# A change to a kernel

A Trainium2 kernel in Tile for eight cores. Each change is traced through the code before it is run; then its result is given, and at the end why.

## The inputs

From the reference program:

~~~python
D_MODEL = 1024
BATCH = 1
SEQ = 1024
DEPTH = 1
CHUNK = 64
EPS = 1e-6
CONV_CH = D_MODEL
CONV_WIDTH = 31
SGU_CH = D_MODEL
SGU_GROUPS = 8
SGU_GROUP_CH = SGU_CH // SGU_GROUPS
SGU_BLOCK = 128
IN_WIDTH = 2 * CONV_CH + 2 * SGU_CH + 2 * D_MODEL
PEER_HEADS = 8
PEER_N_KEYS = 128
PEER_N_EXPERTS = PEER_N_KEYS * PEER_N_KEYS
PEER_TOPK = 16
PEER_D_KEY = 256
PEER_D_HALF = PEER_D_KEY // 2
PEER_TOKEN_BLOCK = 128
kernel_name = "hybrid_conv_sgu_peer_adaln_block"
_drawn_inputs = setup_float32
def setup_float32(seed: int = 0) -> dict:
    key = jax.random.key(0)
    ks = jax.random.split(key, 24)
    f32 = jnp.float32
    L, D = DEPTH, D_MODEL
    def nrm(k, shape, scale):
        return jax.random.normal(k, shape, f32) * scale
    return {
        "x": nrm(ks[0], (BATCH, SEQ, D), 1.0),
        "c": nrm(ks[1], (BATCH, D), 1.0),
        "w_ada": nrm(ks[2], (L, D, 6 * D), 0.5 * D ** -0.5),
        "b_ada": nrm(ks[3], (L, 6 * D), 0.01),
        "g_norm1": 1.0 + nrm(ks[4], (L, D), 0.02),
        "w_in": nrm(ks[5], (L, D, IN_WIDTH), D ** -0.5),
        "conv_dw_w": nrm(ks[6], (L, CONV_WIDTH, CONV_CH), CONV_WIDTH ** -0.5),
        "conv_dw_b": nrm(ks[7], (L, CONV_CH), 0.01),
        "conv_ln_g": 1.0 + nrm(ks[8], (L, CONV_CH), 0.02),
        "conv_ln_b": nrm(ks[9], (L, CONV_CH), 0.01),
        "w_conv_out": nrm(ks[10], (L, CONV_CH, D), CONV_CH ** -0.5),
        "sgu_ln_g": 1.0 + nrm(ks[11], (L, SGU_CH), 0.02),
        "sgu_ln_b": nrm(ks[12], (L, SGU_CH), 0.01),
        "w_spatial": nrm(ks[13], (L, SGU_GROUPS, SGU_BLOCK, SGU_BLOCK), SGU_BLOCK ** -0.5),
        "b_spatial": 1.0 + nrm(ks[14], (L, SGU_GROUPS, SGU_BLOCK), 0.02),
        "w_sgu_out": nrm(ks[15], (L, SGU_CH, D), SGU_CH ** -0.5),
        "w_out": nrm(ks[16], (L, D, D), D ** -0.5),
        "g_norm2": 1.0 + nrm(ks[17], (L, D), 0.02),
        "w_query": nrm(ks[18], (L, D, PEER_HEADS * PEER_D_KEY), D ** -0.5),
        "sub_keys": nrm(ks[19], (L, PEER_HEADS, 2, PEER_N_KEYS, PEER_D_HALF), PEER_D_HALF ** -0.5),
        "expert_u": nrm(ks[20], (L, PEER_N_EXPERTS, D), D ** -0.5),
        "expert_v": nrm(ks[21], (L, PEER_N_EXPERTS, D), 1.0),
        "g_final": 1.0 + nrm(ks[22], (D,), 0.02),
    }
def setup_float32(seed=0):
    import zlib
    import numpy as np
    out = dict(_drawn_inputs(seed))
    spreads = {}
    factors = {'g_norm1': 3.98,
     'conv_dw_b': 64.0,
     'conv_ln_g': 200.0,
     'conv_ln_b': 200.0,
     'sgu_ln_g': 99.017,
     'sgu_ln_b': 200.0,
     'b_spatial': 85.835,
     'g_final': 22.046,
     'g_norm2': 46.895}
    for name, (base, spread) in spreads.items():
        noise = np.random.default_rng([zlib.crc32(name.encode()), seed]).standard_normal(out[name].shape)
        drawn = base * np.exp(spread * noise) if base else spread * noise
        out[name] = jnp.asarray(drawn.astype(out[name].dtype))
    for name, factor in factors.items():
        out[name] = (out[name] * factor).astype(out[name].dtype)
    return out
def setup_inputs():
    return {k: jnp.asarray(v).astype(jnp.bfloat16) for k, v in setup_float32(0).items()}
~~~

## The kernel

This version passes the check below. Parts that the changes do not touch are left out, as marked.

~~~python
from concourse import mybir
import concourse.bass as bass
from concourse.masks import make_identity
from concourse.kernels.custom_comms.mesh import tile_mesh_einops_device
BF = mybir.dt.bfloat16
F32 = mybir.dt.float32
U32 = mybir.dt.uint32
ALU = mybir.AluOpType
ACT = mybir.ActivationFunctionType
AX = mybir.AxisListType
EIGHT = ("core_a", "core_b", "hbm")
GROUPS = [list(range(8))]
EPS = 1e-6
DVE_TAPS = 17
ND = 96
NS = 32
STEPS = 32
PT = 48
GT = 7
GS = 10
SPANS = ((0, 48, 64), (48, 32, 0), (80, 16, 0), (96, 32, 32))
def input_shard_spec():
    return {
        "conv_dw_w": (None, None, EIGHT),
        "conv_dw_b": (None, EIGHT),
    }
def kernel(tc, ins, outs):
    nc = tc.nc
    V, S, T = nc.vector, nc.scalar, nc.tensor
    pid = nc.sync.partition_id()
    def a2a(out, in_, pattern):
        tile_mesh_einops_device(tc, out, in_, rearrange=pattern, replica_groups=GROUPS)
    def gather(out, in_, pattern):
        tile_mesh_einops_device(tc, out, in_, repeat=pattern, replica_groups=GROUPS)
    with tc.sbuf_pool(name="sb", bufs=1) as pool, tc.psum_pool(name="ps", bufs=1) as pp, \
            tc.manual_schedule(engines={mybir.EngineType.PE, mybir.EngineType.SP, mybir.EngineType.DVE, mybir.EngineType.Activation, mybir.EngineType.Pool}):
        def t2(shape, dtype=BF, name="t2"):
            return pool.tile(shape, dtype, name=name, tag="t2k", bufs=8)
        def t4(shape, dtype=F32, name="t4"):
            return pool.tile(shape, dtype, name=name, tag="t4k", bufs=4)
        def mm(shape, dtype=F32, name="mm"):
            return pp.tile(shape, dtype, name=name, tag="mm", bufs=6)
        def sm(shape, dtype=F32, name="sm"):
            return pp.tile(shape, dtype, name=name, tag="sm", bufs=2)
        def keep(shape, dtype, name):
            return pool.tile(shape, dtype, name=name)
        ident = keep([128, 128], BF, "ident")
# ... lines 48 to 58 left out
        nc.gpsimd.memset(mhalf[:], -0.5)
        def rsqrt(out, in_, scale=1.0):
            n, f = out.shape
            V.tensor_scalar(out=out, in0=in_, scalar1=scale, scalar2=EPS, op0=ALU.mult, op1=ALU.add)
            nc.gpsimd.tensor_tensor(out=out, in0=out, in1=mhalf[0:n, 0:f], op=ALU.pow)
# ... lines 64 to 67 left out
        DEP = mybir.DependencyInfo(mybir.DependencyClass.Sync, mybir.DependencyReason.DATA)
        def load(out, in_, after=None):
            d = nc.sync.dma_start(out=out, in_=in_)
            if after is not None:
                tc.add_manual_dep(d.ins, after.ins.name, DEP, reason="keep the exchange's path free")
            if len(issued) >= 4:
                tc.add_manual_dep(d.ins, issued[-4].ins.name, DEP, reason="pace the loads")
            issued.append(d)
        def rows(eng, tile_, dst, ap, n):
            eng.dma_start(out=tile_[dst:dst + n, :], in_=ap.rearrange("o (r c) -> (o r) c", c=128))
        rows(nc.sync, cr, 0, ins["c"][:, :], 8)
        rows(S, br, 0, ins["g_norm1"][:, :], 8)
        xt = pool.tile([128, 8, 1024], BF, name="xt", tag="s16a")
        wada = pool.tile([128, 8, 768], BF, name="wada", tag="wada")
        wav = ins["w_ada"][0].rearrange("(k p) c -> p k c", p=128)
        win = pool.tile([128, 6, 8, 128], BF, name="win", tag="gr0")
        wiv = ins["w_in"][0].rearrange("(k p) (s g c) -> p s k g c", p=128, s=6, g=8)
        def load_x(i, eng_load):
            eng_load(xt[:, i, :], ins["x"][0, i * 128:(i + 1) * 128, :])
        def load_win(s_, eng_load):
            eng_load(win[:, s_], wiv[:, s_, :, bass.ds(pid, 1), :].rearrange("p k o c -> p k (o c)"))
        def plain(o, i):
            nc.sync.dma_start(out=o, in_=i)
# ... lines 91 to 101 left out
        UT = pool.tile([128, 8, 2048], BF, name="UT", tag="s32u")
        sgu = pool.tile([128, 8, 1024], BF, name="sgu", tag="s32q")
# ... lines 104 to 111 left out
        S.activation(out=th[:], in_=cv[:], func=ACT.Tanh, scale=0.5)
        cs = keep([128, 8], F32, "cs")
        V.scalar_tensor_tensor(out=cs[:], in0=th[:], scalar=1.0, in1=cv[:], op0=ALU.add, op1=ALU.mult)
        c2 = keep([128, 8, 2], BF, "c2")
        V.tensor_scalar(out=c2[:, :, 0], in0=cs[:], scalar1=0.5, scalar2=None, op0=ALU.mult)
        V.scalar_tensor_tensor(out=c2[:, :, 1], in0=cs[:], scalar=0.5, in1=c2[:, :, 0], op0=ALU.mult, op1=ALU.subtract)
        ssq = keep([128, 8], F32, "ssq")
        rr = keep([128, 8], F32, "rr")
        def stats(i, act):
            junk = UT[:, i, 0:1024]
            if act:
                S.activation(out=junk, in_=xt[:, i, :], func=ACT.Square, accum_out=ssq[:, i:i + 1])
            else:
                V.scalar_tensor_tensor(out=junk, in0=xt[:, i, :], scalar=1.0, in1=xt[:, i, :],
                                       op0=ALU.mult, op1=ALU.mult, accum_out=ssq[:, i:i + 1])
        def diag(qt):
            cl = slice(2 * qt, 2 * qt + 2)
            nc.gpsimd.tensor_scalar(out=rr[:, cl], in0=ssq[:, cl], scalar1=1.0 / 1024, scalar2=EPS, op0=ALU.mult, op1=ALU.add)
            nc.gpsimd.tensor_tensor(out=rr[:, cl], in0=rr[:, cl], in1=mhalf[:, 0:2], op=ALU.pow)
            for i in (2 * qt, 2 * qt + 1):
                nc.gpsimd.tensor_scalar(out=dr[:, i, :], in0=ident[:], scalar1=rr[:, i:i + 1], scalar2=None, op0=ALU.mult)
        nT = pool.tile([128, 8, 1024], BF, name="nT", tag="s16b")
        def xhat_mm(qt):
            res = []
            for h in range(4):
                ps = mm([128, 2, 256], name="xps")
                for k in (0, 1):
                    for i in range(2):
                        T.matmul(ps[:, k, i * 128:(i + 1) * 128], lhsT=xt[:, 2 * qt + i, (2 * h + k) * 128:(2 * h + k + 1) * 128],
                                 rhs=dr[:, 2 * qt + i, :], start=True, stop=True)
                res.append(ps)
            return res
        def xhat_out(qt, pss):
            for k in (0, 2, 1, 3, 4, 6, 5, 7):
                dst = nT[:, k, qt * 256:(qt + 1) * 256]
                ps = pss[k // 2][:, k % 2, :]
                if k // 2 % 2 == 0:
                    S.activation(out=dst, in_=ps, func=ACT.Identity, scale=sc1[:, k:k + 1], bias=modT[:, k:k + 1])
                else:
                    V.tensor_scalar(out=dst, in0=ps, scalar1=sc1[:, k:k + 1], scalar2=modT[:, k:k + 1],
                                    op0=ALU.mult, op1=ALU.add)
        modT = keep([128, 48], F32, "modT")
        modb = keep([128, 6], F32, "modb")
        def modulation(j0, nj):
            mps = sm([128, nj, 2], name="mps")
            for j in range(nj):
                for k in range(8):
                    T.matmul(mps[:, j, :], lhsT=wada[:, k, (j0 + j) * 128:(j0 + j + 1) * 128], rhs=c2[:, k, :],
                             start=(k == 0), stop=(k == 7))
            return mps
        def modulation_out(mps, j0, nj):
            ml = keep([128, nj], F32, "modl%d" % j0)
            V.tensor_reduce(out=ml[:], in_=mps[:], axis=AX.X, op=ALU.add)
            V.tensor_tensor(out=modb[:, j0:j0 + nj], in0=ml[:], in1=vc[:, 8 + j0:8 + j0 + nj], op=ALU.add)
        def modulation_send(j0, nj):
            gather(modT[:, 8 * j0:8 * (j0 + nj)].rearrange("p (r j) -> p r j", r=8), modb[:, j0:j0 + nj], "R p j -> S p R j")
# ... lines 168 to 202 left out
        uring = pool.tile([128, 6, 1024], BF, name="uring", tag="wada")
        uraw = []
        euv = ins["expert_u"].rearrange("o (r i p) d -> (o r) i p d", r=8, p=128)
        def load_u(n):
            for i in range(len(uraw), min(len(uraw) + n, done_u[0] + 6, 16)):
                u_ = uring[:, i % 6, :]
                load(u_, euv[bass.ds(pid, 1), i].rearrange("o p d -> (o p) d"))
                uraw.append(u_)
        done_u = [0]
        def u_transposes(n, pick=lambda i: True, hold=False):
            held = []
            for i in range(done_u[0], min(done_u[0] + n, 16)):
                load_u(i + 1 - len(uraw) if i >= len(uraw) else 0)
                ps = sm([128, 8, 128], BF, name="ups")
                for k in range(8):
                    T.transpose(ps[:, k, :], uraw[i][:, k * 128:(k + 1) * 128], ident[:])
                held.append((i, ps, pick(i)))
                if not hold:
                    u_out(held)
                    held = []
                done_u[0] += 1
            return held
        def u_out(held):
            for i, ps, act in held:
                if act:
                    S.activation(out=UT[:, :, i * 128:(i + 1) * 128], in_=ps[:], func=ACT.Copy)
                else:
                    V.tensor_copy(UT[:, :, i * 128:(i + 1) * 128], ps[:])
        wcs = pool.tile([128, 2, 8, 1024], BF, name="wcs", tag="s32w")
# ... lines 232 to 234 left out
        V.scalar_tensor_tensor(out=sc1[:], in0=modT[:, 8:16], scalar=1.0, in1=vc[:, 0:8], op0=ALU.add, op1=ALU.mult)
# ... lines 236 to 239 left out
        def pT(s_, hf):
            ps = mm([128, 512], name="pps")
            for k in range(8):
                T.matmul(ps[:], lhsT=win[:, s_, k, :], rhs=nT[:, k, hf * 512:(hf + 1) * 512], start=(k == 0), stop=(k == 7))
            return ps
        def pq(s_, qt):
            ps = mm([128, 256], name="pq")
            for k in range(8):
                T.matmul(ps[:], lhsT=win[:, s_, k, :], rhs=nT[:, k, qt * 256:(qt + 1) * 256], start=(k == 0), stop=(k == 7))
            return ps
        def zgate(qt):
            pg = pq(1, qt)
            return pg
        def ztanh(pg):
            tg = t2([128, 256], F32, name="tg")
            S.activation(out=tg[:], in_=pg[:], func=ACT.Tanh, scale=0.5)
            return tg
        def zval(qt, tg):
            pv = pq(0, qt)
            V.scalar_tensor_tensor(out=zp[:, 30 + qt * 256:30 + (qt + 1) * 256], in0=tg[:], scalar=1.0, in1=pv[:],
                                   op0=ALU.add, op1=ALU.mult)
        acc = t4([128, 1024], F32, name="acc")
        first = 31 - DVE_TAPS
        def dve_taps(pairs):
            for hf, k in pairs:
                ah = acc[:, hf * 512:(hf + 1) * 512]
                src = zp[:, k + hf * 512:k + hf * 512 + 512]
                if k == first:
                    V.tensor_scalar(out=ah, in0=src, scalar1=dwh[:, k:k + 1], scalar2=dwb, op0=ALU.mult, op1=ALU.add)
                else:
                    V.scalar_tensor_tensor(out=ah, in0=src, scalar=dwh[:, k:k + 1], in1=ah, op0=ALU.mult, op1=ALU.add)
# ... lines 271 to 294 left out
        V.tensor_scalar(out=dwh[:], in0=vt[:, 0:31], scalar1=0.5, scalar2=None, op0=ALU.mult)
# ... lines 296 to 327 left out
        S.activation(out=vt[:, 32:64], in_=vps2[:], func=ACT.Copy)
# ... lines 329 to 337 left out
        def conv_mm(hf):
            ps = mm([128, 512], name="cps")
            for k in range(first):
                T.matmul(ps[:], lhsT=dg[:, k, :], rhs=zp[:, k + hf * 512:k + hf * 512 + 512], start=(k == 0), stop=(k == first - 1))
            return ps
        zs = t2([128, 8, 128], name="zs")
        def conv_out(hf, ps):
            V.tensor_tensor(out=zs[:].rearrange("p a b -> p (a b)")[:, hf * 512:(hf + 1) * 512], in0=ps[:],
                            in1=acc[:, hf * 512:(hf + 1) * 512], op=ALU.add)
# ... lines 347 to 356 left out
        V.bn_aggr(out=mv[:], in_=st6[:])
# ... lines 358 to 362 left out
        V.tensor_scalar(out=vh[:], in0=vflat, scalar1=mv[:, 0:1], scalar2=vrs[:], op0=ALU.subtract, op1=ALU.mult)
        V.tensor_tensor(out=vh[:], in0=vh[:], in1=gB, op=ALU.mult)
        vl = t2([128, 1024], name="vl")
        V.tensor_tensor(out=vl[:], in0=vh[:], in1=bB, op=ALU.add)
# ... lines 367 to 370 left out
        S.activation(out=wsT[:], in_=wps[:], func=ACT.Copy)
# ... lines 372 to 375 left out
        S.activation(out=xoT[:], in_=xps[:], func=ACT.Copy)
# ... lines 377 to 379 left out
        V.tensor_scalar(out=g1h[:], in0=modT[:, 16:24], scalar1=0.5, scalar2=None, op0=ALU.mult)
        V.scalar_tensor_tensor(out=sc2[:], in0=modT[:, 32:40], scalar=1.0, in1=gn2, op0=ALU.add, op1=ALU.mult)
        zr = t2([128, 8, 128], name="zr")
        wo = pool.tile([128, 8, 1024], BF, name="wo", tag="s16a")
        wov = ins["w_out"][0].rearrange("(k p) c -> p k c", p=128)
        gs_ = pool.tile([128, 8, 2, 128], BF, name="gs_", tag="t4k", bufs=4)
        for s_ in (4, 5):
            for hf in range(2):
                ps = pT(s_, hf)
                S.activation(out=gs_[:, 4 * hf:4 * hf + 4, s_ - 4, :], in_=ps[:].rearrange("p (a b) -> p a b", a=4),
                             func=ACT.Tanh, scale=0.5)
            if s_ == 4:
                for q in range(8):
                    load(wo[:, q:q + 1], wov[:, q:q + 1])
        gr = pool.tile([128, 8, 2, 128], BF, name="gr", tag="t4k", bufs=4)
        a2a(zr[:], zs[:], "R p S f -> S p R f")
        a2a(gr[:].rearrange("p r s f -> p r (s f)"), gs_[:].rearrange("p r s f -> p r (s f)"), "R p S f -> S p R f")
        identf = keep([128, 128], F32, "identf")
        V.tensor_copy(identf[:], ident[:])
        gt = t2([128, 8, 128], name="gt")
        for q in range(2):
            ps = mm([128, 4, 128], name="mixps")
            for i in range(4):
                g = 4 * q + i
                T.matmul(ps[:, i, :], lhsT=vl[:, g * 128:(g + 1) * 128], rhs=wsT[:, g, :], start=True, stop=True)
            mx = t2([128, 4, 128], name="mx")
            V.tensor_tensor(out=mx[:], in0=ps[:], in1=bsB.rearrange("p (g i) -> p g i", g=8)[:, 4 * q:4 * q + 4, :], op=ALU.add)
            got_gt = V.tensor_tensor(out=gt[:, 4 * q:4 * q + 4, :], in0=mx[:], in1=ur[:, 4 * q:4 * q + 4, :], op=ALU.mult)
        u_transposes(2)
        held = u_transposes(1, hold=True)
        zq = t2([128, 8, 128], name="zq")
        S.activation(out=zq[:, 0:4, :], in_=zr[:, 0:4, :], func=ACT.Square)
        V.tensor_tensor(out=zq[:, 4:8, :], in0=zr[:, 4:8, :], in1=zr[:, 4:8, :], op=ALU.mult)
        u_out(held)
        S.activation(out=warm[:], in_=mhalf[:, 0:1], func=ACT.Silu)
# ... lines 415 to 417 left out
        wq = pool.tile([128, 8, 2048], BF, name="wq", tag="s32q")
# ... lines 419 to 424 left out
        for k in range(8):
            T.matmul(sps[:, 1:2], lhsT=zq[:, k, :], rhs=ones[:, 0:1], start=(k == 0), stop=(k == 7))
        mu = keep([128, 2], F32, "mu")
        V.tensor_copy(mu[:], sps[:])
        var = keep([128, 1], F32, "var")
        V.scalar_tensor_tensor(out=var[:], in0=mu[:, 0:1], scalar=mu[:, 0:1], in1=mu[:, 1:2], op0=ALU.mult, op1=ALU.subtract)
        V.tensor_scalar(out=var[:], in0=var[:], scalar1=0.0, scalar2=None, op0=ALU.min)
        rs = keep([128, 1], F32, "rs")
        rsqrt(rs[:], var[:], -1.0)
        dz = t2([128, 2, 128], F32, name="dz")
        V.tensor_scalar(out=dz[:, 0, :], in0=identf[:], scalar1=mu[:, 0:1], scalar2=rs[:], op0=ALU.mult, op1=ALU.mult)
        S.activation(out=dz[:, 1, :], in_=identf[:], func=ACT.Copy, scale=rs[:])
        mb = t4([128, 8, 128], F32, name="mb")
        def proj(q, w, src):
            ps = mm([128, 4, 128], name="prj")
            for i in range(4):
                for k in range(8):
                    T.matmul(ps[:, i, :], lhsT=w[:, k, (4 * q + i) * 128:(4 * q + i + 1) * 128], rhs=src[:, k, :],
                             start=(k == 0), stop=(k == 7))
            return ps
        pb = [proj(0, wcs[:, 1], gt)]
        bps = mm([128, 2, 128], name="bps")
        T.matmul(bps[:], lhsT=onef[:], rhs=dz[:], start=True, stop=True)
        pb.append(proj(1, wcs[:, 1], gt))
        held = u_transposes(2, lambda i: False, hold=True)
# ... lines 450 to 464 left out
        S.activation(out=warm[:], in_=mhalf[:, 0:1], func=ACT.Gelu_apprx_tanh)
# ... lines 466 to 496 left out
        held = u_transposes(2, hold=True)
# ... lines 498 to 501 left out
        V.tensor_copy(r2s[:], rps[:])
        r2 = keep([128, 1], F32, "r2")
        rsqrt(r2[:], r2s[:])
        u_out(held)
        u_transposes(1)
        dn = t2([128, 128], F32, name="dn")
        V.tensor_scalar(out=dn[:], in0=identf[:], scalar1=r2[:], scalar2=None, op0=ALU.mult)
        nps = mm([128, 128], name="nps")
        T.matmul(nps[:], lhsT=onef[:], rhs=dn[:], start=True, stop=True)
        held = u_transposes(1, hold=True)
        n2f = t4([128, 8, 128], F32, name="n2f")
        n2 = t2([128, 8, 128], name="n2")
        for q in range(4):
            kk = slice(2 * q, 2 * q + 2)
            V.tensor_tensor(out=n2f[:, kk, :], in0=hT[:, kk, :], in1=nps[:].unsqueeze(1).to_broadcast([128, 2, 128]), op=ALU.mult)
            for k in (2 * q, 2 * q + 1):
                if k not in (3, 5, 7):
                    S.activation(out=n2[:, k, :], in_=n2f[:, k, :], func=ACT.Identity, scale=sc2[:, k:k + 1], bias=modT[:, 24 + k:25 + k])
                else:
                    V.tensor_scalar(out=n2[:, k, :], in0=n2f[:, k, :], scalar1=sc2[:, k:k + 1], scalar2=modT[:, 24 + k:25 + k],
                                    op0=ALU.mult, op1=ALU.add)
        u_out(held)
        n2a = pool.tile([128, 8, 8, ND], BF, name="n2a", tag="s16b")
        gather(n2a[:], n2[:, :, 0:ND], "R p k t -> S p R k t")
        n2x = t2([128, 8, 4, NS], name="n2x")
        nc.gpsimd.tensor_copy(n2x[:], n2[:, :, ND:128].unsqueeze(2).to_broadcast([128, 8, 4, NS]))
        key = pool.tile([128, 16, 128], U32, name="key", tag="s16a")
        keyf = key[:].bitcast(F32)
        def scores(q, qT):
            ss = mm([128, 4, 128], name="scps")
            for i in range(4):
                T.matmul(ss[:, i, :], lhsT=qT[:, i, :], rhs=skT[:, 4 * q + i, :], start=True, stop=True)
            V.scalar_tensor_tensor(out=key[:, 4 * q:4 * q + 4, :], in0=ss[:].bitcast(U32), scalar=0xFFFFFF80,
                                   in1=jiota[:].unsqueeze(1).to_broadcast([128, 4, 128]),
                                   op0=ALU.bitwise_and, op1=ALU.bitwise_or)
            cs_ = range(4 * q, 4 * q + 4)
            for c in cs_:
                V.max(out=tv[:, c, 0:8], in_=keyf[:, c, :])
            for c in cs_:
                V.match_replace(out=keyf[:, c, :], in_to_replace=tv[:, c, 0:8], in_values=keyf[:, c, :], imm_value=-3.0e38)
            for c in cs_:
                V.max(out=tv[:, c, 8:16], in_=keyf[:, c, :])
        topk = pool.tile([128, 2400], U32, name="topk", tag="gr0")
        used = [0]
        def carve(a, b, dtype):
            n = a * b
            ap = topk[:, used[0]:used[0] + n]
            used[0] += n
            if dtype != U32:
                ap = ap.bitcast(dtype)
            return ap.rearrange("p (a b) -> p a b", a=a)
# ... lines 553 to 568 left out
        Vt = pool.tile([128, 16, 1024], BF, name="Vt", tag="s32q")
# ... lines 570 to 572 left out
        ga_ = pool.tile([128, 16384], BF, name="ga_", tag="s32w")
        ga = ga_[:, 0:16 * 8 * ND].rearrange("p (i r t) -> p i r t", i=16, r=8)
        def phase_a(st):
            i, th_ = divmod(st, 2)
            ps = mm([128, 4, ND], name="aps")
            for k in range(8):
                T.matmul(ps[:], lhsT=UT[:, k, i * 128:(i + 1) * 128], rhs=n2a[:, 4 * th_:4 * th_ + 4, k, 0:ND],
                         start=(k == 0), stop=(k == 7))
            S.activation(out=ga[:, i, 4 * th_:4 * th_ + 4, :], in_=ps[:], func=ACT.Gelu_apprx_tanh)
        phase_a(0)
        scores(3, pend)
        n2r = t2([128, 8, 128], name="n2r")
        for st in range(1, GT):
            phase_a(st)
            if st in (2, 3):
                ps = mm([128, 4, 128], name="nrp")
                for i in range(4):
                    T.matmul(ps[:, i, :], lhsT=n2x[:, 4 * (st - 2) + i].rearrange("p j t -> p (j t)"), rhs=ident[:], start=True, stop=True)
                S.activation(out=n2r[:, 4 * (st - 2):4 * (st - 2) + 4, :], in_=ps[:], func=ACT.Copy)
        tvu = tv.bitcast(U32)
        ix = carve(16, 16, U32)
        V.tensor_scalar(out=ix, in0=tvu, scalar1=127, scalar2=None, op0=ALU.bitwise_and)
        val = carve(16, 16, U32)
        V.tensor_scalar(out=val, in0=tvu, scalar1=0xFFFFFF80, scalar2=None, op0=ALU.bitwise_and)
        ixh = carve(8, 16, U32)
        ixv = ix.rearrange("p (h two) j -> p h two j", two=2)
        valv = val.bitcast(F32).rearrange("p (h two) j -> p h two j", two=2)
        V.tensor_scalar(out=ixh, in0=ixv[:, :, 0, :], scalar1=7, scalar2=None, op0=ALU.logical_shift_left)
        cand = carve(8, 50, F32)
        ce = carve(8, 50, U32)
        def candidates(out, first_, second, op):
            off = 0
            for a, nb in ((0, 16), (1, 8), (2, 5), (3, 4), (4, 3)):
                V.tensor_tensor(out=out[:, :, off:off + nb], in0=first_[:, :, a:a + 1].to_broadcast([128, 8, nb]),
                                in1=second[:, :, 0:nb], op=op)
                off += nb
            for a in (5, 6, 7):
                V.tensor_tensor(out=out[:, :, off:off + 2], in0=first_[:, :, a:a + 1].to_broadcast([128, 8, 2]),
                                in1=second[:, :, 0:2], op=op)
                off += 2
            V.tensor_tensor(out=out[:, :, off:off + 8], in0=first_[:, :, 8:16],
                            in1=second[:, :, 0:1].to_broadcast([128, 8, 8]), op=op)
# ... lines 615 to 617 left out
        V.tensor_scalar(out=m1[:], in0=cand[:, :, 0], scalar1=1.0, scalar2=None, op0=ALU.add)
        V.tensor_tensor(out=cand, in0=cand, in1=m1[:].unsqueeze(2).to_broadcast([128, 8, 50]), op=ALU.subtract)
        V.scalar_tensor_tensor(out=ce, in0=cand.bitcast(U32), scalar=0xFFFFC000, in1=ce,
                               op0=ALU.bitwise_and, op1=ALU.bitwise_or)
# ... lines 622 to 631 left out
        V.tensor_scalar(out=d2, in0=kvu, scalar1=0xFFFFC000, scalar2=None, op0=ALU.bitwise_and)
        e1 = carve(8, 16, U32)
        V.tensor_scalar(out=e1, in0=kvu, scalar1=0x3F80, scalar2=7, op0=ALU.bitwise_and, op1=ALU.logical_shift_right)
        e2 = carve(8, 16, U32)
        V.tensor_scalar(out=e2, in0=kvu, scalar1=127, scalar2=None, op0=ALU.bitwise_and)
        trio = keep([128, 3, 128], BF, "trio")
        V.tensor_copy(trio[:, 0, :], e1.rearrange("p h j -> p (h j)"))
        V.tensor_copy(trio[:, 1, :], e2.rearrange("p h j -> p (h j)"))
        ex = carve(8, 16, F32)
        S.activation(out=ex, in_=d2.bitcast(F32), func=ACT.Exp, bias=1.0)
        esum = keep([128, 8], F32, "esum")
        V.tensor_reduce(out=esum[:], in_=ex, axis=AX.X, op=ALU.add)
        einv = keep([128, 8], F32, "einv")
        V.reciprocal(einv[:], esum[:])
        V.tensor_tensor(out=trio[:, 2, :].rearrange("p (h j) -> p h j", h=8), in0=ex,
                        in1=einv[:].unsqueeze(2).to_broadcast([128, 8, 16]), op=ALU.mult)
        pick = t2([128, 4, 128], name="pick")
        nc.gpsimd.memset(pick[:], 0.0)
        for j in range(4):
            nc.gpsimd.tensor_copy(pick[:, j, j * NS:(j + 1) * NS], ident[:, ND:128])
        sel = keep([128, NS], BF, "sel")
        nc.gpsimd.tensor_copy(sel[:], ident[:, 0:NS])
        for j in range(1, 4):
            nc.gpsimd.tensor_tensor(out=sel[:], in0=sel[:], in1=ident[:, j * NS:(j + 1) * NS], op=ALU.add)
        iot = t2([128, 128, 8], name="iot")
        nc.gpsimd.iota(iot[:], pattern=[[1, 128], [0, 8]], base=0, channel_multiplier=0, allow_small_or_imprecise_dtypes=True)
        for st in range(GT, GS):
            phase_a(st)
        tps = sm([128, 3, 128], BF, name="tps")
        for i in range(3):
            T.transpose(tps[:, i, :], trio[:, i, :], ident[:])
        triT = keep([128, 3, 128], BF, "triT")
        sxp = mm([128, 3, STEPS], name="sxp")
        for j in range(4):
            T.matmul(sxp[:], lhsT=pick[:, j, :], rhs=trio[:].rearrange("p r (s j) -> p r s j", j=4)[:, :, :, j],
                     start=(j == 0), stop=(j == 3))
        sx = keep([128, 3, STEPS], F32, "sx")
        V.tensor_copy(sx[:], sxp[:])
        sidx = keep([128, STEPS], U32, "sidx")
        V.scalar_tensor_tensor(out=sidx[:], in0=sx[:, 0, :], scalar=128.0, in1=sx[:, 1, :], op0=ALU.mult, op1=ALU.add)
        V.tensor_copy(triT[:], tps[:])
        gt_early = pool.tile([128, 8192], BF, name="gt_early", tag="gr0")
        chunk_span = [p for p in range(3) for _ in range(SPANS[p][1] // 8)]
        def gate_view(ap, p):
            return ap.rearrange("p (r i t) -> p r i t", r=8, i=16)
        Gr = [gate_view(gt_early[:, 0:6144], 0), gate_view(ga_[:, 16 * 8 * ND:], 1), gate_view(gt_early[:, 6144:], 2)]
        Gsend = []
        gv = pool.tile([128, 8, 1024], BF, name="gv", tag="s16a")
        def send_g(p, dst):
            a2a(dst.rearrange("p r i t -> p r (i t)"), Gsend[p].rearrange("p (s i) t -> p s (i t)", s=8), "R p S f -> S p R f")
        def one_hots(ch):
            t0 = ch * 8
            oa = t2([128, 128, 8], name="oa")
            ob = t2([128, 128, 8], name="ob")
            def bc(r):
                return triT[:, r, t0:t0 + 8].unsqueeze(1).to_broadcast([128, 128, 8])
            V.tensor_tensor(out=oa[:], in0=iot[:], in1=bc(0), op=ALU.is_equal)
            V.tensor_tensor(out=ob[:], in0=iot[:], in1=bc(1), op=ALU.is_equal)
            V.tensor_tensor(out=ob[:], in0=ob[:], in1=bc(2), op=ALU.mult)
            return oa, ob
        def gate_chunk(ch, oa, ob):
            p = chunk_span[ch]
            t0, n, _ = SPANS[p]
            c0 = ch - t0 // 8
            if c0 == 0:
                if p == 0:
                    gw = pool.tile([128, 128, n], BF, name="gw", tag="wada")
                    Gsend.append(gw[:])
                else:
                    Gsend.append(gv[:, 4 * p - 4:4 * p - 4 + n // 8, :].rearrange("p a b -> p (a b)").rearrange("p (j t) -> p j t", t=n))
            for q in range(2):
                ps = mm([128, 4, 128], name="gps")
                for t in range(4):
                    T.matmul(ps[:, t, :], lhsT=ob[:, :, q * 4 + t], rhs=oa[:, :, q * 4 + t], start=True, stop=True)
                l0 = c0 * 8 + q * 4
                S.activation(out=Gsend[p][:, :, l0:l0 + 4], in_=ps[:].rearrange("p t j -> p j t"), func=ACT.Copy)
            if c0 == n // 8 - 1:
                send_g(p, Gr[p])
        def gate_mult(p, i):
            t0, n, _ = SPANS[p]
            V.tensor_tensor(out=ga[:, i, :, t0:t0 + n], in0=ga[:, i, :, t0:t0 + n],
                            in1=Gr[p][:, :, i, :], op=ALU.mult)
        def fetch(dst, table, st):
            nc.gpsimd.indirect_dma_start(out=dst, out_offset=None, in_=ins[table][0],
                                         in_offset=bass.IndirectOffsetOnAxis(ap=sidx[:, st:st + 1], axis=0))
        urows, nxt = {}, [0, 0, 0]
# ... lines 718 to 720 left out
        def fetch_u(n):
            for st in range(nxt[0], min(nxt[0] + n, STEPS)):
                if st % 2 == 0:
                    t_ = t4([128, 2, 1024], BF, name="urow")
                    urows[st], urows[st + 1] = t_[:, 0], t_[:, 1]
                fetch(urows[st], "expert_u", st)
                nxt[0] += 1
        hdone = [0]
        def dot(n, by_dve=False):
            for st in range(nxt[1], min(nxt[1] + n, STEPS)):
                r_ = urows.pop(st)
                if by_dve:
                    V.scalar_tensor_tensor(out=r_, in0=r_, scalar=1.0, in1=n2r[:].rearrange("p k c -> p (k c)"),
                                           op0=ALU.mult, op1=ALU.mult, accum_out=dots[:, st:st + 1])
                else:
                    V.tensor_tensor(out=r_, in0=r_, in1=n2r[:].rearrange("p k c -> p (k c)"), op=ALU.mult)
                    S.activation(out=r_, in_=r_, func=ACT.Copy, accum_out=dots[:, st:st + 1])
                nxt[1] += 1
                if st % 2:
                    fetch_u(2)
                if st % 4 == 1:
                    weigh(st // 4)
        def weigh(groups):
            if groups > hdone[0]:
                g = slice(4 * hdone[0], 4 * groups)
                n = g.stop - g.start
                hdone[0] = groups
                S.activation(out=hs[:, g], in_=dots[:, g], func=ACT.Gelu_apprx_tanh)
                V.tensor_tensor(out=hs[:, g], in0=hs[:, g], in1=sx[:, 2, g], op=ALU.mult)
                V.tensor_tensor(out=hsel[:, g, :], in0=sel[:].unsqueeze(1).to_broadcast([128, n, NS]),
                                in1=hs[:, g].unsqueeze(2).to_broadcast([128, n, NS]), op=ALU.mult)
        def vslot(st):
            return vslots[st % 24]
        def fetch_v(n):
            for st in range(nxt[2], min(nxt[2] + n, STEPS)):
                fetch(vslot(st), "expert_v", st)
                nxt[2] += 1
        NCH = ND // 8
        fetch_u(8)
        oh = {}
        for ch in range(2):
            oh[ch] = one_hots(ch)
        vslots = []
        chunk_at = {GS + 2 + ch * 20 // 12: ch for ch in range(NCH)}
        mults = list(range(16))
        for st in range(GS, 32):
            phase_a(st)
            if st in chunk_at:
                ch = chunk_at[st]
                gate_chunk(ch, *oh.pop(ch))
                if ch + 2 < NCH:
                    oh[ch + 2] = one_hots(ch + 2)
                if ch == 5:
                    vbuf2 = pool.tile([128, 6, 1024], BF, name="vbuf2", tag="wada")
                    vslots += [vbuf2[:, i, :] for i in range(6)] + [gv[:, i, :] for i in (6, 7)]
                if ch == 9:
                    vslots += [gv[:, i, :] for i in range(4)]
                if ch == 11:
                    vslots += [gv[:, i, :] for i in (4, 5)]
            if st >= GS + 2 and st % 7:
                dot(1, st % 3 == 0)
            if st > 21:
                fetch_v(1)
            if st > 19:
                while mults and mults[0] <= st // 2 - 2 and len(mults) > 2 * (31 - st):
                    gate_mult(0, mults.pop(0))
        for i in mults:
            gate_mult(0, i)
        post = pool.tile([128, 16384], BF, name="post", tag="s32u")
        vslots += [post[:, 6144 + i * 1024:7168 + i * 1024] for i in range(10)]
        yx = sm([128, 8, NS], name="yx")
        def sparse_v(c):
            if c == 0:
                T.matmul(yx[:], lhsT=zero[:], rhs=Vt[:, 0, 0:8 * NS], start=True, stop=False, skip_group_check=True)
            for st in range(4 * c, 4 * c + 4):
                for k in range(8):
                    T.matmul(yx[:, k, :], lhsT=vslot(st)[:, k * 128:(k + 1) * 128], rhs=hsel[:, st, :],
                             start=False, stop=(st == STEPS - 1), skip_group_check=True)
        fin_state = {}
        fin_all = pool.tile([128, 1024], BF, name="fin_all")
        fa_all = pool.tile([128, 8, 1024], BF, name="fa_all", tag="s16b")
        def ysend(p, k0, nk):
            t0, n, _ = SPANS[p]
            o = t0 * 64 + k0 * 8 * n
            return post[:, o:o + nk * 8 * n].rearrange("p (s k t) -> p s k t", s=8, k=nk)
        def exchange(p, k0, nk):
            n = SPANS[p][1]
            yr = t4([128, 2048], BF, name="yr")[:, 0:8 * nk * n].rearrange("p (r k t) -> p r k t", r=8, k=nk)
            a2a(yr.rearrange("p r k t -> p r (k t)"), ysend(p, k0, nk).rearrange("p s k t -> p s (k t)"), "R p S f -> S p R f")
            return yr
        def residual(p, src, k0, nk):
            t0, n, _ = SPANS[p]
            ks = slice(k0, k0 + nk)
            bc = [128, nk, n]
            if p not in fin_state:
                fin_state[p] = (pool.tile([128, 8, PT], BF, name="hg", bufs=2)[:, :, 0:n], pool.tile([128, 8, PT], BF, name="fq", bufs=2)[:, :, 0:n])
            hg, fq = fin_state[p]
            xs = t2([128, 512], F32, name="xs")[:, 0:nk * n].rearrange("p (k t) -> p k t", k=nk)
            got = None
            if p < 3:
                got = V.tensor_reduce(out=xs, in_=src.rearrange("p r k t -> p k t r"), axis=AX.X, op=ALU.add)
                src = xs
            V.tensor_tensor(out=xs, in0=src, in1=modT[:, 40 + k0:40 + k0 + nk].unsqueeze(2).to_broadcast(bc), op=ALU.mult)
            V.tensor_tensor(out=xs, in0=xs, in1=hT[:, ks, t0:t0 + n], op=ALU.add)
            S.activation(out=fq[:, ks, :], in_=xs, func=ACT.Square)
            V.tensor_tensor(out=hg[:, ks, :], in0=xs, in1=gfin[:, ks].unsqueeze(2).to_broadcast(bc), op=ALU.mult)
            return got
        def norm(p):
# ... lines 829 to 833 left out
            fs = pool.tile([PT, 1], F32, name="fs", bufs=2)[0:n]
            V.tensor_copy(fs, fps[:])
            fr = pool.tile([PT, 1], F32, name="fr", bufs=2)[0:n]
            rsqrt(fr, fs)
            ops_ = sm([n, 8, 128], BF, name="ops_")
            for k in range(8):
                T.transpose(ops_[:, k, :], hg[:, k, :], ident[:])
            fin_state[p] = (ops_, fr)
        def finish(p):
            ops_, fr = fin_state[p]
            t0, n, base = SPANS[p]
            fin, fa = fin_all[base:base + n], fa_all[base:base + n]
            V.tensor_scalar(out=fin[:, 0:640], in0=ops_[:, 0:5, :].rearrange("p k d -> p (k d)"), scalar1=fr, scalar2=None, op0=ALU.mult)
            S.activation(out=fin[:, 640:1024], in_=ops_[:, 5:8, :].rearrange("p k d -> p (k d)"), func=ACT.Copy, scale=fr)
            gather(fa, fin, "R p f -> S p R f")
        def store(p, after=None):
            t0, n, base = SPANS[p]
            d = nc.sync.dma_start(out=outs[0][0].rearrange("(r t) d -> t r d", r=8)[t0:t0 + n], in_=fa_all[base:base + n])
            if after is not None:
                tc.add_manual_dep(d.ins, after.ins.name, DEP, reason="keep the exchange's path free")
        def v_step(p, k, nk):
            t0, n, _ = SPANS[p]
            ps = mm([128, 8, n], name="yps")
            for i in range(16):
                T.matmul(ps[:], lhsT=Vt[:, i, k * 128:(k + 1) * 128], rhs=ga[:, i, :, t0:t0 + n], start=(i == 0), stop=(i == 15))
            S.activation(out=ysend(p, k // nk * nk, nk)[:, :, k % nk, :], in_=ps[:], func=ACT.Copy)
            if p < 2:
                gate_mult(p + 1, 2 * k)
                gate_mult(p + 1, 2 * k + 1)
        for k in range(8):
            v_step(0, k, 4)
            dot(2, k % 2 == 0)
            fetch_v(1 if k < 4 else 2)
            if k in (3, 5, 7):
                sparse_v((k - 3) // 2)
            if k == 4:
                residual(0, exchange(0, 0, 4), 0, 4)
        weigh(STEPS // 4)
        fetch_v(2)
        for k in range(8):
            v_step(1, k, 4)
            if k == 0:
                yr = exchange(0, 4, 4)
            if k in (0, 2, 3, 5, 6):
                sparse_v((0, 2, 3, 5, 6).index(k) + 3)
            fetch_v((2, 2, 2, 2, 2, 2, 2, 2)[k])
            if k == 1:
                residual(0, yr, 4, 4)
            if k == 4:
                norm(0)
                finish(0)
                store(0)
                yr = exchange(1, 0, 4)
        residual(3, yx[:], 0, 8)
        residual(1, yr, 0, 4)
        yr = exchange(1, 4, 4)
        for k in range(8):
# ... lines 891 to 902 left out
        yr = exchange(2, 4, 4)
# ... lines 904 to 909 left out
~~~

## The check

Each version is built for the chip and then run in the instruction-level simulator with its race detector on. The run must end, and the outputs must be finite and agree with the reference within bounds. A version can fail by a data race, a semaphore race, a deadlock, NaN or inf, wrong values, a read of memory that it has not written, or a refusal by the build. The simulator fills memory that was never written with NaN and refuses most reads of bytes that still belong to an earlier tile. Tile gives a tile its slot at its first write; tiles of one tag take their slots in the order in which the code first writes them, while other ready work may be reordered; a deadlock over slots is found when the kernel is built. The race detector takes semaphore waits and drains, with what follows from them, as order. Queue order serves between TensorE's matmuls and transposes, except in the row-tile case below; on another engine it does not order a compute instruction's write after an earlier compute instruction's read, whatever the distance. It also counts as data races, when nothing orders them, two engines on one PSUM bank and 32-partition quadrant, reads included; two matmuls from different row tiles of one tiling mode into one bank and quadrant; and two Pool instructions in which different Q7 cores both read or both write the same 16 partitions, the cores being counted from each operand's start partition. A wait on an engine's compute instruction covers its earlier compute instructions. Most reads of SBUF or PSUM bytes last written under another tensor's name are refused, padding included.

## Change 1, to the kernel above

~~~diff
--- before.py
+++ after.py
@@ -12,13 +12,14 @@
 GROUPS = [list(range(8))]
 EPS = 1e-6
 DVE_TAPS = 17
-ND = 96
-NS = 32
-STEPS = 32
-PT = 48
+ND = 88
+NS = 40
+NJ = 3
+STEPS = 43
+PT = 40
 GT = 7
 GS = 10
-SPANS = ((0, 48, 64), (48, 32, 0), (80, 16, 0), (96, 32, 32))
+SPANS = ((0, 40, 0), (40, 32, 0), (72, 16, 32), (88, 40, 64))
 def input_shard_spec():
     return {
         "conv_dw_w": (None, None, EIGHT),
@@ -394,8 +395,6 @@
         gr = pool.tile([128, 8, 2, 128], BF, name="gr", tag="t4k", bufs=4)
         a2a(zr[:], zs[:], "R p S f -> S p R f")
         a2a(gr[:].rearrange("p r s f -> p r (s f)"), gs_[:].rearrange("p r s f -> p r (s f)"), "R p S f -> S p R f")
-        identf = keep([128, 128], F32, "identf")
-        V.tensor_copy(identf[:], ident[:])
         gt = t2([128, 8, 128], name="gt")
         for q in range(2):
             ps = mm([128, 4, 128], name="mixps")
@@ -432,8 +431,8 @@
         rs = keep([128, 1], F32, "rs")
         rsqrt(rs[:], var[:], -1.0)
         dz = t2([128, 2, 128], F32, name="dz")
-        V.tensor_scalar(out=dz[:, 0, :], in0=identf[:], scalar1=mu[:, 0:1], scalar2=rs[:], op0=ALU.mult, op1=ALU.mult)
-        S.activation(out=dz[:, 1, :], in_=identf[:], func=ACT.Copy, scale=rs[:])
+        V.tensor_scalar(out=dz[:, 0, :], in0=ident[:], scalar1=mu[:, 0:1], scalar2=rs[:], op0=ALU.mult, op1=ALU.mult)
+        S.activation(out=dz[:, 1, :], in_=ident[:], func=ACT.Copy, scale=rs[:])
         mb = t4([128, 8, 128], F32, name="mb")
         def proj(q, w, src):
             ps = mm([128, 4, 128], name="prj")
@@ -505,7 +504,7 @@
         u_out(held)
         u_transposes(1)
         dn = t2([128, 128], F32, name="dn")
-        V.tensor_scalar(out=dn[:], in0=identf[:], scalar1=r2[:], scalar2=None, op0=ALU.mult)
+        V.tensor_scalar(out=dn[:], in0=ident[:], scalar1=r2[:], scalar2=None, op0=ALU.mult)
         nps = mm([128, 128], name="nps")
         T.matmul(nps[:], lhsT=onef[:], rhs=dn[:], start=True, stop=True)
         held = u_transposes(1, hold=True)
@@ -521,10 +520,13 @@
                     V.tensor_scalar(out=n2[:, k, :], in0=n2f[:, k, :], scalar1=sc2[:, k:k + 1], scalar2=modT[:, 24 + k:25 + k],
                                     op0=ALU.mult, op1=ALU.add)
         u_out(held)
-        n2a = pool.tile([128, 8, 8, ND], BF, name="n2a", tag="s16b")
-        gather(n2a[:], n2[:, :, 0:ND], "R p k t -> S p R k t")
-        n2x = t2([128, 8, 4, NS], name="n2x")
-        nc.gpsimd.tensor_copy(n2x[:], n2[:, :, ND:128].unsqueeze(2).to_broadcast([128, 8, 4, NS]))
+        n2a_ = pool.tile([128, 8192], BF, name="n2a_", tag="s16b")
+        n2a = n2a_[:, 0:64 * ND].rearrange("p (r k t) -> p r k t", r=8, k=8)
+        gather(n2a, n2[:, :, 0:ND], "R p k t -> S p R k t")
+        n2x = t2([128, 8, 128], name="n2x")
+        nc.gpsimd.tensor_copy(n2x[:, :, 0:NJ * NS].rearrange("p k (j t) -> p k j t", j=NJ),
+                              n2[:, :, ND:128].unsqueeze(2).to_broadcast([128, 8, NJ, NS]))
+        nc.gpsimd.tensor_copy(n2x[:, :, NJ * NS:128], n2[:, :, ND:ND + 128 - NJ * NS])
         key = pool.tile([128, 16, 128], U32, name="key", tag="s16a")
         keyf = key[:].bitcast(F32)
         def scores(q, qT):
@@ -587,7 +589,7 @@
             if st in (2, 3):
                 ps = mm([128, 4, 128], name="nrp")
                 for i in range(4):
-                    T.matmul(ps[:, i, :], lhsT=n2x[:, 4 * (st - 2) + i].rearrange("p j t -> p (j t)"), rhs=ident[:], start=True, stop=True)
+                    T.matmul(ps[:, i, :], lhsT=n2x[:, 4 * (st - 2) + i, :], rhs=ident[:], start=True, stop=True)
                 S.activation(out=n2r[:, 4 * (st - 2):4 * (st - 2) + 4, :], in_=ps[:], func=ACT.Copy)
         tvu = tv.bitcast(U32)
         ix = carve(16, 16, U32)
@@ -645,13 +647,13 @@
         V.reciprocal(einv[:], esum[:])
         V.tensor_tensor(out=trio[:, 2, :].rearrange("p (h j) -> p h j", h=8), in0=ex,
                         in1=einv[:].unsqueeze(2).to_broadcast([128, 8, 16]), op=ALU.mult)
-        pick = t2([128, 4, 128], name="pick")
+        pick = t2([128, NJ, 128], name="pick")
         nc.gpsimd.memset(pick[:], 0.0)
-        for j in range(4):
+        for j in range(NJ):
             nc.gpsimd.tensor_copy(pick[:, j, j * NS:(j + 1) * NS], ident[:, ND:128])
         sel = keep([128, NS], BF, "sel")
         nc.gpsimd.tensor_copy(sel[:], ident[:, 0:NS])
-        for j in range(1, 4):
+        for j in range(1, NJ):
             nc.gpsimd.tensor_tensor(out=sel[:], in0=sel[:], in1=ident[:, j * NS:(j + 1) * NS], op=ALU.add)
         iot = t2([128, 128, 8], name="iot")
         nc.gpsimd.iota(iot[:], pattern=[[1, 128], [0, 8]], base=0, channel_multiplier=0, allow_small_or_imprecise_dtypes=True)
@@ -662,9 +664,14 @@
             T.transpose(tps[:, i, :], trio[:, i, :], ident[:])
         triT = keep([128, 3, 128], BF, "triT")
         sxp = mm([128, 3, STEPS], name="sxp")
-        for j in range(4):
-            T.matmul(sxp[:], lhsT=pick[:, j, :], rhs=trio[:].rearrange("p r (s j) -> p r s j", j=4)[:, :, :, j],
-                     start=(j == 0), stop=(j == 3))
+        full = 128 // NJ
+        for j in range(NJ):
+            T.matmul(sxp[:, :, 0:full], lhsT=pick[:, j, :],
+                     rhs=trio[:, :, 0:NJ * full].rearrange("p r (s j) -> p r s j", j=NJ)[:, :, :, j],
+                     start=(j == 0), stop=(j == NJ - 1))
+        for j in range(128 - NJ * full):
+            T.matmul(sxp[:, :, full:full + 1], lhsT=pick[:, j, :], rhs=trio[:, :, NJ * full + j:NJ * full + j + 1],
+                     start=(j == 0), stop=(j == 128 - NJ * full - 1))
         sx = keep([128, 3, STEPS], F32, "sx")
         V.tensor_copy(sx[:], sxp[:])
         sidx = keep([128, STEPS], U32, "sidx")
@@ -674,9 +681,12 @@
         chunk_span = [p for p in range(3) for _ in range(SPANS[p][1] // 8)]
         def gate_view(ap, p):
             return ap.rearrange("p (r i t) -> p r i t", r=8, i=16)
-        Gr = [gate_view(gt_early[:, 0:6144], 0), gate_view(ga_[:, 16 * 8 * ND:], 1), gate_view(gt_early[:, 6144:], 2)]
+        gs1, gs2 = 128 * SPANS[0][1], 128 * (SPANS[0][1] + SPANS[2][1])
+        gd1 = 128 * ND + 128 * SPANS[1][1]
+        Gr = [gate_view(gt_early[:, 0:gs1], 0), gate_view(ga_[:, 128 * ND:gd1], 1), gate_view(gt_early[:, gs1:gs2], 2)]
         Gsend = []
         gv = pool.tile([128, 8, 1024], BF, name="gv", tag="s16a")
+        wv = pool.tile([128, 6, 1024], BF, name="wv", tag="wada")
         def send_g(p, dst):
             a2a(dst.rearrange("p r i t -> p r (i t)"), Gsend[p].rearrange("p (s i) t -> p s (i t)", s=8), "R p S f -> S p R f")
         def one_hots(ch):
@@ -695,8 +705,7 @@
             c0 = ch - t0 // 8
             if c0 == 0:
                 if p == 0:
-                    gw = pool.tile([128, 128, n], BF, name="gw", tag="wada")
-                    Gsend.append(gw[:])
+                    Gsend.append(wv[:, 0:n // 8, :].rearrange("p a b -> p (a b)").rearrange("p (j t) -> p j t", t=n))
                 else:
                     Gsend.append(gv[:, 4 * p - 4:4 * p - 4 + n // 8, :].rearrange("p a b -> p (a b)").rearrange("p (j t) -> p j t", t=n))
             for q in range(2):
@@ -742,7 +751,7 @@
                     weigh(st // 4)
         def weigh(groups):
             if groups > hdone[0]:
-                g = slice(4 * hdone[0], 4 * groups)
+                g = slice(4 * hdone[0], min(4 * groups, STEPS))
                 n = g.stop - g.start
                 hdone[0] = groups
                 S.activation(out=hs[:, g], in_=dots[:, g], func=ACT.Gelu_apprx_tanh)
@@ -750,9 +759,9 @@
                 V.tensor_tensor(out=hsel[:, g, :], in0=sel[:].unsqueeze(1).to_broadcast([128, n, NS]),
                                 in1=hs[:, g].unsqueeze(2).to_broadcast([128, n, NS]), op=ALU.mult)
         def vslot(st):
-            return vslots[st % 24]
+            return vslots[st]
         def fetch_v(n):
-            for st in range(nxt[2], min(nxt[2] + n, STEPS)):
+            for st in range(nxt[2], min(nxt[2] + n, len(vslots))):
                 fetch(vslot(st), "expert_v", st)
                 nxt[2] += 1
         NCH = ND // 8
@@ -760,8 +769,10 @@
         oh = {}
         for ch in range(2):
             oh[ch] = one_hots(ch)
-        vslots = []
-        chunk_at = {GS + 2 + ch * 20 // 12: ch for ch in range(NCH)}
+        vslots = [gv[:, 6, :], gv[:, 7, :], wv[:, 5, :], n2a_[:, 64 * ND:64 * ND + 1024], n2a_[:, 64 * ND + 1024:64 * ND + 2048],
+                  gt_early[:, gs2:gs2 + 1024], ga_[:, gd1:gd1 + 1024]]
+        fetch_v(2)
+        chunk_at = {GS + 2 + ch * 20 // NCH: ch for ch in range(NCH)}
         mults = list(range(16))
         for st in range(GS, 32):
             phase_a(st)
@@ -770,16 +781,14 @@
                 gate_chunk(ch, *oh.pop(ch))
                 if ch + 2 < NCH:
                     oh[ch + 2] = one_hots(ch + 2)
-                if ch == 5:
-                    vbuf2 = pool.tile([128, 6, 1024], BF, name="vbuf2", tag="wada")
-                    vslots += [vbuf2[:, i, :] for i in range(6)] + [gv[:, i, :] for i in (6, 7)]
-                if ch == 9:
+                if ch == 4:
+                    vslots += [wv[:, i, :] for i in range(5)]
+                if ch == 8:
                     vslots += [gv[:, i, :] for i in range(4)]
-                if ch == 11:
+                if ch == 10:
                     vslots += [gv[:, i, :] for i in (4, 5)]
-            if st >= GS + 2 and st % 7:
+            if st >= GS + 2:
                 dot(1, st % 3 == 0)
-            if st > 21:
                 fetch_v(1)
             if st > 19:
                 while mults and mults[0] <= st // 2 - 2 and len(mults) > 2 * (31 - st):
@@ -788,17 +797,18 @@
             gate_mult(0, i)
         post = pool.tile([128, 16384], BF, name="post", tag="s32u")
         vslots += [post[:, 6144 + i * 1024:7168 + i * 1024] for i in range(10)]
+        vslots += (vslots[0:3] + vslots[5:])[:STEPS - len(vslots)]
         yx = sm([128, 8, NS], name="yx")
         def sparse_v(c):
             if c == 0:
                 T.matmul(yx[:], lhsT=zero[:], rhs=Vt[:, 0, 0:8 * NS], start=True, stop=False, skip_group_check=True)
-            for st in range(4 * c, 4 * c + 4):
+            for st in range(4 * c, min(4 * c + 4, STEPS)):
                 for k in range(8):
                     T.matmul(yx[:, k, :], lhsT=vslot(st)[:, k * 128:(k + 1) * 128], rhs=hsel[:, st, :],
                              start=False, stop=(st == STEPS - 1), skip_group_check=True)
         fin_state = {}
         fin_all = pool.tile([128, 1024], BF, name="fin_all")
-        fa_all = pool.tile([128, 8, 1024], BF, name="fa_all", tag="s16b")
+        fa_box = []
         def ysend(p, k0, nk):
             t0, n, _ = SPANS[p]
             o = t0 * 64 + k0 * 8 * n
@@ -842,13 +852,15 @@
         def finish(p):
             ops_, fr = fin_state[p]
             t0, n, base = SPANS[p]
-            fin, fa = fin_all[base:base + n], fa_all[base:base + n]
+            if not fa_box:
+                fa_box.append(pool.tile([128, 8, 1024], BF, name="fa_all", tag="s16b"))
+            fin, fa = fin_all[base:base + n], fa_box[0][base:base + n]
             V.tensor_scalar(out=fin[:, 0:640], in0=ops_[:, 0:5, :].rearrange("p k d -> p (k d)"), scalar1=fr, scalar2=None, op0=ALU.mult)
             S.activation(out=fin[:, 640:1024], in_=ops_[:, 5:8, :].rearrange("p k d -> p (k d)"), func=ACT.Copy, scale=fr)
             gather(fa, fin, "R p f -> S p R f")
         def store(p, after=None):
             t0, n, base = SPANS[p]
-            d = nc.sync.dma_start(out=outs[0][0].rearrange("(r t) d -> t r d", r=8)[t0:t0 + n], in_=fa_all[base:base + n])
+            d = nc.sync.dma_start(out=outs[0][0].rearrange("(r t) d -> t r d", r=8)[t0:t0 + n], in_=fa_box[0][base:base + n])
             if after is not None:
                 tc.add_manual_dep(d.ins, after.ins.name, DEP, reason="keep the exchange's path free")
         def v_step(p, k, nk):
@@ -863,20 +875,22 @@
         for k in range(8):
             v_step(0, k, 4)
             dot(2, k % 2 == 0)
-            fetch_v(1 if k < 4 else 2)
+            fetch_v(1)
             if k in (3, 5, 7):
                 sparse_v((k - 3) // 2)
             if k == 4:
-                residual(0, exchange(0, 0, 4), 0, 4)
-        weigh(STEPS // 4)
-        fetch_v(2)
+                yr = exchange(0, 0, 4)
+            if k == 5:
+                residual(0, yr, 0, 4)
         for k in range(8):
             v_step(1, k, 4)
             if k == 0:
                 yr = exchange(0, 4, 4)
-            if k in (0, 2, 3, 5, 6):
-                sparse_v((0, 2, 3, 5, 6).index(k) + 3)
-            fetch_v((2, 2, 2, 2, 2, 2, 2, 2)[k])
+            dot(2, k % 2 == 0)
+            if nxt[1] == STEPS:
+                weigh(-(-STEPS // 4))
+            sparse_v(k + 3)
+            fetch_v(3)
             if k == 1:
                 residual(0, yr, 4, 4)
             if k == 4:
~~~

### Trace

1. Hunks in diff order.
 - Constants: ND 88, NS 40, new NJ 3, STEPS 43, PT 40, new SPANS.
 - `identf` goes; `dz` and `dn` read `ident` (bf16).
 - `n2a` becomes a view of `n2a_` (8192 elements, s16b); `n2x` becomes [128, 8, 128], filled by two Pool copies.
 - `pick`, `sel` and the `nrp` operand follow NJ; `sxp` is built by two matmul groups.
 - `Gr` offsets become gs1, gs2, gd1; `wv` (tag wada) replaces `gw` and `vbuf2`.
 - `weigh` is clipped; `vslot` indexes a 43-entry list; `fetch_v` stops at its length; `chunk_at` changes.
 - `fa_all` is created in the first `finish`.
 - The p=0 and p=1 loops get new dot, fetch, sparse and residual placement.

2. Identity operands. `dz[:, 0, :]`, `dz[:, 1, :]` and `dn` are F32 outputs with bf16 input and fp32 [P,1] scalars. The Trainium skill's VectorE page allows scalars at their own dtype, converted on load. 0 and 1 are exact in bf16. Closed.

3. `n2x`: the first copy fills columns 0..119, 3 × 40 tokens. The second fills 120..127 from `n2[:, :, 88:96]`. All 128 columns exist before the `nrp` matmul, so `n2r` is finite on every partition.

4. `pick` and `sel`: `pick[:, j, 40j:40j+40]` takes `ident[:, 88:128]`, which is 40 wide; columns 120..127 stay at the memset zero. `sel` adds three 40-column slices ending at 120, so rows 120..127 of `sel` are zero.

5. `sxp` [128, 3, 43] F32 is 516 bytes, inside one bank. `full` = 42. Group one covers 126 choices into columns 0..41, j = 0, 1, 2. Group two has 128 − 126 = 2 matmuls into column 42.
 Does its `start=True` damage columns 0..41? The skill's PSUM page says that the flag clears the bits over the bank, not the data, and group one is already finished. Column 42 on partitions 0..39 is choice 126, on 40..79 choice 127, and on 80..127 zero. Those rows give index 0 and weight 0: a legal fetch with a zero contribution. Closed.

6. Gate regions. gs1 = 5120, gs2 = 7168, gd1 = 11264 + 4096 = 15360. `Gr` sizes are 128 × 40, 128 × 32 and 128 × 16, each matching `gate_view`. `Gsend[0]` is wv rows 0..4 (5120 elements); p=1 uses gv rows 0..3, p=2 rows 4..5.
 `chunk_span` has 5 + 4 + 2 = 11 = NCH entries. `chunk_at` keys are 12, 13, 15, 17, 19, 21, 22, 24, 26, 28, 30: distinct and below 32. Sends occur at ch 4, 8, 10, exactly where the slots are added.

7. Slots. The initial seven are gv 6, gv 7, wv 5, `n2a_` 5632..6656 and 6656..7680, `gt_early` 7168..8192, and `ga_` 15360..16384. All are in bounds and outside the live views. Then +5, +4, +2, +10 gives 28. The tail takes 15 of `vslots[0:3] + vslots[5:]`: st 28, 29, 30 use slots 0, 1, 2 and st 31..42 use slots 5..16.
 `post` slots start at 6144; `ysend` ends at 88 × 64 = 5632. Closed.

8. Fetch against use.
 - Two fetches come first; by st 16 there are 7, at st 19..23 the count reaches 12, at st 26..29 it is 16, at st 31 it is 18. The p=0 loop brings it to 26.
 - p=1 k=0: `sparse_v(3)` reads 12..15, then st 26, 27, 28 are fetched. Slot 0 was read by `sparse_v(0)`.
 - k=3: `sparse_v(6)` reads 24..27, then 35, 36, 37 go to slots 9, 10, 11.
 - k=5: `sparse_v(8)` reads 32..35, fetched at k=2 and k=3; then 41 and 42 go to slots 15 and 16, read at k=0 and k=1.
 - k=7: `sparse_v(10)` reads 40..42, with `stop` at st 42.
 Every read follows its own fetch, and every overwrite is written later than the old reader, so the tracked dependencies order it.

9. Dots and weights. The main loop does 20 dots (st 12..31), p=0 makes 36, and p=1 makes 38, 40, 42, 43. Dot 41 at k=2 calls `weigh(10)`; at k=3 `weigh(11)` takes slice(40, 43), n = 3. `sparse_v(10)` comes at k=7. At k=0 `sparse_v(3)` needs group 3, and `weigh(9)` has run by then. Later calls of `weigh(11)` find `hdone` at 11.
 st 42 opens a two-row tile whose second row is never fetched; no dot reads it.

10. Does the t4k tag (4 slots) deadlock? At p=0 k=4, after dot 29, tiles for st 30..37 hold all four slots. `yr` of `exchange(0, 0, 4)` then waits for dots 30 and 31. Those stand at k=5, ahead of `residual(0, yr, 0, 4)` on the same engines, and their rows are already fetched. The next `urow` (38, 39) waits either for `yr`, freed by that residual's reduce, or for dots 32 and 33, whose rows are present. Pool may stall there, but nothing those dots need lies behind the stall.
 At p=1 k=0 `exchange(0, 4, 4)` meets st 36..42 in four tiles. Dots 36 and 37 follow in that trip, and the residual is at k=1. The moved residual closes the cycle question.

11. Single-slot tags.
 - `fa_all` is first written at p=1 k=4. Its predecessor `n2a_` is last read by `sparse_v(1)` at p=0 k=5; slots 3 and 4 are excluded from reuse.
 - `wv` follows `uring`, whose transposes feed UT; their last calls are in left-out lines. `gw` stood at the same point, and `wv` is first written in chunk 0 at st 12.
 - `gv` is now written before the loop. Its predecessor `key` is last read in `scores(3)`.
 - `gt_early` is first written by the st 5 fetch at st 15, after `topk`'s printed readers.

12. PSUM. `yx` is 8 × 40 × 4 = 1280 bytes, the zero matmul covers all 320 columns from `Vt[:, 0, 0:320]`, and it opens the group alone in its bank. `norm(0)` and `finish(0)` still have the other sm slot. `aps` is 1408 bytes and `yps` at most 1280.

13. Output spans: partitions 0..39, 0..31, 32..47, 64..103. Starts are 0, 32 and 64, with 16 partitions at 32 and 40 at 64. p=0 overlaps p=1 and, on 32..39, p=2 in `fin_all` and `fa_all`. Is a late `store(0)` overwritten? It is traced before the later gathers, as a read of the same tile, so they wait. Later calls and part of `norm` are left out. `hg`, `fq` and `fs` at PT 40 hold every n.

14. Space. `hsel` grows 1392 bytes if its shape is [128, STEPS, NS] (definition left out); `sx`, `sidx`, `dots`, `hs` and `sel` add about 280. `identf` gives back 512, and `hg` with `fq` 512. The growth is near 650 bytes; the total cannot be formed.

15. Forecast. No printed line leads to a failure. The riskiest new access is the n2a_ tail used as V slots 3 and 4 under a tag that `fa_all` later takes. `vslots += (vslots[0:3] + vslots[5:])[:STEPS - len(vslots)]` keeps those slots out of reuse, and the `fa_box` creation comes after their last read. The remaining doubt is space and the left-out tail. The version is expected to pass.

Verdict before the run: it passes the check (chance of passing: 82 in 100).

### Result

The version passed the check.

## Why change 1 passed

A near version deadlocked:

~~~text
concourse.bass_interp.DeadlockException: Deadlock detected!
Tile yr_2632 (needed by I-2634, InstRemoteDMABroadcastHostgenTriggerAnt from custom_comms/mesh.py::135) is waiting for a slot of tag 't4k' of pool 'sb' (bufs=4); all of that tag's slots are held by urow_2485, urow_2517, urow_2554, urow_2619.
If the tiles on a line above must be live at the same time, raise bufs= for their tag or give some of them another tag.
Core 0, ins I-2635, InstRegisterAlu from custom_comms/mesh.py::135 deadlocked waiting for instruction I-2634, InstRemoteDMABroadcastHostgenTriggerAnt from custom_comms/mesh.py::135 to start in instruction I-2635
[cut]
~~~

From that version to this one:

~~~diff
--- before.py
+++ after.py
@@ -809,5 +809,5 @@
         fin_state = {}
         fin_all = pool.tile([128, 1024], BF, name="fin_all")
-        fa_all = pool.tile([128, 8, 1024], BF, name="fa_all", tag="s16b")
+        fa_box = []
         def ysend(p, k0, nk):
             t0, n, _ = SPANS[p]
@@ -853,5 +853,7 @@
             ops_, fr = fin_state[p]
             t0, n, base = SPANS[p]
-            fin, fa = fin_all[base:base + n], fa_all[base:base + n]
+            if not fa_box:
+                fa_box.append(pool.tile([128, 8, 1024], BF, name="fa_all", tag="s16b"))
+            fin, fa = fin_all[base:base + n], fa_box[0][base:base + n]
             V.tensor_scalar(out=fin[:, 0:640], in0=ops_[:, 0:5, :].rearrange("p k d -> p (k d)"), scalar1=fr, scalar2=None, op0=ALU.mult)
             S.activation(out=fin[:, 640:1024], in_=ops_[:, 5:8, :].rearrange("p k d -> p (k d)"), func=ACT.Copy, scale=fr)
@@ -859,5 +861,5 @@
         def store(p, after=None):
             t0, n, base = SPANS[p]
-            d = nc.sync.dma_start(out=outs[0][0].rearrange("(r t) d -> t r d", r=8)[t0:t0 + n], in_=fa_all[base:base + n])
+            d = nc.sync.dma_start(out=outs[0][0].rearrange("(r t) d -> t r d", r=8)[t0:t0 + n], in_=fa_box[0][base:base + n])
             if after is not None:
                 tc.add_manual_dep(d.ins, after.ins.name, DEP, reason="keep the exchange's path free")
@@ -878,5 +880,7 @@
                 sparse_v((k - 3) // 2)
             if k == 4:
-                residual(0, exchange(0, 0, 4), 0, 4)
+                yr = exchange(0, 0, 4)
+            if k == 5:
+                residual(0, yr, 0, 4)
         for k in range(8):
             v_step(1, k, 4)
~~~

The easiest place to break was tag `t4k`, whose four slots serve both `urow` and `yr`. With 43 steps and a dot in every trip from st 12, 20 dots are done before the first v loop and 30 after `dot(2, k % 2 == 0)` at k = 4. `fetch_u(8)` plus 15 refills has then filled st 30 to 37: four tiles, all live.

The near version wrote `residual(0, exchange(0, 0, 4), 0, 4)` there. `yr` needs the slot of st 30 and 31. Those dots start on the vector engine, where the order is manual, behind the reduce that reads `yr`. The message shows the slot half of this: `yr_2632` waits while four `urow` tiles hold every slot; the order on the vector engine is read from the code. It does not print the trip, but k = 4 is the only exchange whose ordering differs between the two versions, and the other hunks only move the `tile()` call of `fa_all`, which has tag `s16b` and takes its slot at its first write; so that is the place.

Splitting the line into `yr = exchange(0, 0, 4)` and `residual(0, yr, 0, 4)` at k = 5 lets dots 30 and 31 release a tile first. At the next loop's k = 0, st 36 to 42 again hold four tiles, but dots 36 and 37 precede the residual at k = 1.

The earlier kernel had done 27 dots of 32 at k = 4, so only three tiles were live. The slot rule comes from the check's text and the message.

On a chip. No chip run of this version is shown, and a pass in the simulator leaves that open.

The trace in hindsight. The forecast was right. Step 10 decided it: it counted st 30 to 37 in four tiles, found `yr` waiting for dots 30 and 31, and saw that the moved residual removes the cycle. The near version's message confirms that risk. Step 15 nevertheless ranked the `n2a_` tail first, while the shown break was in `t4k`. The result settles the open space doubt of step 14, the unseen calls after `exchange(2, 4, 4)` and in `norm` (steps 12 and 13), and the last `uring` use in step 11, which rested on left-out lines. These are settled for the check only.

To carry over. When a change adds steps whose buffers share a slot tag with an exchange's receive tile, count the live tiles at each exchange, and check that the work releasing a slot precedes, on its engine, the first reader of the received tile.
